# A change to a kernel

A Trainium2 kernel in raw Bass. Each change is traced through the code before it is run; then its result is given, and at the end why.

## The inputs

From the reference program:

~~~python
D_MODEL = 1024
BATCH = 1
SEQ = 1024
DEPTH = 1
CHUNK = 64
D_RNN = 1280
N_LRU_BLOCKS = 16
LRU_BLOCK = D_RNN // N_LRU_BLOCKS
CONV_WIDTH = 4
LRU_C = 8.0
N_HEADS = 16
N_KV_HEADS = 4
HEAD_DIM = 64
Q_GROUP = N_HEADS // N_KV_HEADS
WINDOW = 128
WINDOW_CHUNKS = WINDOW // CHUNK
D_ATTN = N_HEADS * HEAD_DIM
D_KV = N_KV_HEADS * HEAD_DIM
D_FF = ((-(-8 * D_MODEL // 3)) + 255) // 256 * 256
RMS_EPS = 1e-6
IN_SPLITS = [D_RNN, D_RNN, D_ATTN, D_KV, D_KV, D_MODEL, D_MODEL]
D_IN = sum(IN_SPLITS)
kernel_name = "hybrid_rglru_swa_sink_alibi_sandwich"
_drawn_inputs = setup_inputs
def setup_inputs(seed: int = 0) -> dict:
    key = jax.random.key(seed)
    ks = jax.random.split(key, 24)
    f32 = jnp.float32
    L = DEPTH
    def nrm(k, shape, fan_in):
        return jax.random.normal(k, shape, f32) * (fan_in ** -0.5)
    def gain(k, shape):
        return 1.0 + 0.05 * jax.random.normal(k, shape, f32)
    u = jax.random.uniform(ks[9], (L, D_RNN), f32, 0.9, 0.999)
    a0 = u ** (1.0 / LRU_C)
    lru_lambda = jnp.log(a0) - jnp.log1p(-a0)
    return {
        "x": jax.random.normal(ks[0], (BATCH, SEQ, D_MODEL), f32),
        "norm_pre_mix": gain(ks[1], (L, D_MODEL)),
        "w_in": nrm(ks[2], (L, D_MODEL, D_IN), D_MODEL),
        "conv_w": nrm(ks[3], (L, CONV_WIDTH, D_RNN), CONV_WIDTH),
        "conv_b": 0.02 * jax.random.normal(ks[4], (L, D_RNN), f32),
        "w_rg": nrm(ks[5], (L, N_LRU_BLOCKS, LRU_BLOCK, LRU_BLOCK), LRU_BLOCK),
        "b_rg": 0.02 * jax.random.normal(ks[6], (L, D_RNN), f32),
        "w_ig": nrm(ks[7], (L, N_LRU_BLOCKS, LRU_BLOCK, LRU_BLOCK), LRU_BLOCK),
        "b_ig": 0.02 * jax.random.normal(ks[8], (L, D_RNN), f32),
        "lru_lambda": lru_lambda,
        "attn_sinks": 0.5 * jax.random.normal(ks[10], (L, N_HEADS), f32),
        "w_lru_br": nrm(ks[11], (L, D_RNN, D_MODEL), D_RNN),
        "w_attn_br": nrm(ks[12], (L, D_ATTN, D_MODEL), D_ATTN),
        "b_gate": 0.02 * jax.random.normal(ks[13], (L, 2 * D_MODEL), f32),
        "w_out": nrm(ks[14], (L, D_MODEL, D_MODEL), D_MODEL),
        "norm_post_mix": gain(ks[15], (L, D_MODEL)),
        "norm_pre_ffn": gain(ks[16], (L, D_MODEL)),
        "w_ffn_gate": nrm(ks[17], (L, D_MODEL, D_FF), D_MODEL),
        "w_ffn_up": nrm(ks[18], (L, D_MODEL, D_FF), D_MODEL),
        "w_ffn_down": nrm(ks[19], (L, D_FF, D_MODEL), D_FF),
        "norm_post_ffn": gain(ks[20], (L, D_MODEL)),
    }
def setup_inputs(seed=0):
    import zlib
    import numpy as np
    out = dict(_drawn_inputs(seed))
    spreads = {}
    factors = {'b_rg': 8.0, 'b_ig': 8.0, 'b_gate': 8.0}
    for name, (base, spread) in spreads.items():
        noise = np.random.default_rng([zlib.crc32(name.encode()), seed]).standard_normal(out[name].shape)
        drawn = base * np.exp(spread * noise) if base else spread * noise
        out[name] = __import__('jax').numpy.asarray(drawn.astype(out[name].dtype))
    for name, factor in factors.items():
        out[name] = (out[name] * factor).astype(out[name].dtype)
    return out
~~~

## The kernel

This version passes the check below. Parts that the changes do not touch are left out, as marked.

~~~python
from contextlib import ExitStack
import numpy as np
import concourse.bass as bass
from concourse import mybir
F32 = mybir.dt.float32
F32R = mybir.dt.float32r
ACT = mybir.ActivationFunctionType
ALU = mybir.AluOpType
AX_X = mybir.AxisListType.X
P = 128
D = 1024
KD = D // P
SEQ = 1024
T = 512
HALVES = SEQ // T
D_RNN = 1280
KR = D_RNN // P
# ... lines 18 to 20 left out
HEADS, KV_HEADS, HD = 16, 4, 64
GRP = HEADS // KV_HEADS
D_KV = KV_HEADS * HD
PAIRS = KV_HEADS // 2
# ... lines 25 to 29 left out
LRU_C = 8.0
MASKED = -1e30
RING = 4
CAP = 4 * P
UNIT = [4, 4]
GATE = [3, 3]
L_HEAD = UNIT + UNIT
# ... lines 37 to 42 stand in the diff
DOWN = [4, 4, 4, 4, 3, 3]
MIX_STAGES = [("head", L_HEAD, 2), ("step", L_STEP, 2), ("tail", L_TAIL, 1), ("v", V_BLOCKS, 1),
              ("q", UNIT, KD), ("a", A_STEP, KD), ("b", B_STEP, KD), ("o", UNIT, KD)]
FFN_STAGES = [("f", F_STEP, KF), ("d", DOWN, KD)]
def stage_bases(stages, base):
    out = {}
    for name, sizes, groups in stages:
        out[name] = base
        base += len(sizes) * groups
    return out, base
BASE = []
_n = 0
for _h in range(HALVES):
    _b, _n = stage_bases(MIX_STAGES, _n)
    BASE.append(_b)
for _h in range(HALVES):
    _b, _n = stage_bases(FFN_STAGES, _n)
    BASE[_h].update(_b)
# ... lines 61 to 63 left out
for _name, _w in [("g_pre_mix", KD), ("g_post_mix", KD), ("g_pre_ffn", KD), ("g_post_ffn", KD),
                  ("conv_w", TAPS * KR), ("conv_b", KR), ("lam", KR), ("sink", 8),
                  ("b_rg", KR), ("b_ig", KR), ("b_gate_lru", KD), ("b_gate_attn", KD)]:
# ... lines 67 to 73 left out
def build(nc, x_d, par_d, alibi_d, eye_d, w_d, x1_d, out_d):
    with ExitStack() as ctx:
        cursor = [0]
        def at(name, shape, dt, offset=None):
            size = 4 * int(np.prod(shape[1:]))
            size = (size + 31) // 32 * 32
            if offset is None:
                offset = cursor[0]
                cursor[0] += size
            return nc.alloc_sbuf_tensor_at(name, shape, dt, offset=offset + sbuf0)
        def sem(name):
            return ctx.enter_context(nc.semaphore(name))
        sbuf0 = (nc.sbuf_base + 31) // 32 * 32
        w_raw = at("w_raw", [P, RING, CAP], F32)
        w_hi = at("w_hi", [P, RING, CAP], F32R)
        w_lo = at("w_lo", [P, RING, CAP], F32R)
        par = at("par", [P, N_PARAMS], F32)
        half_b = at("half_b", [P, N_PARAMS - HALVED], F32)
        sp = at("sp", [P, 4, KR], F32)
        sp2 = at("sp2", [P, KR], F32)
# ... lines 94 to 97 left out
        u_carry = at("u_carry", [P, KR, TAPS - 1], F32)
        h_carry = at("h_carry", [P, KR], F32)
# ... lines 100 to 102 left out
        acc_lo = at("acc_lo", [P, T], F32R, cursor[0])
        sq = at("sq", [P, T], F32)
        acc_hi_a = at("acc_hi_a", [P, T], F32R, cursor[0])
        rstd_a = at("rstd_a", [P, T], F32)
        acc_hi_b = at("acc_hi_b", [P, T], F32R, cursor[0])
        rstd_b = at("rstd_b", [P, T], F32)
        reg_t = cursor[0]
# ... lines 110 to 114 left out
        reg_h = cursor[0]
# ... lines 116 to 119 left out
        reg_b = cursor[0]
        lru_hi = at("lru_hi", [P, KR, T], F32R)
        lru_lo = at("lru_lo", [P, KR, T], F32R)
        mg_hi = at("mg_hi", [P, KD, T], F32R, reg_b)
        mg_lo = at("mg_lo", [P, KD, T], F32R, reg_b + 4 * KD * T)
        reg_c = cursor[0]
        q_hi = at("q_hi", [P, KD // 2, 2 * T], F32R)
        q_lo = at("q_lo", [P, KD // 2, 2 * T], F32R)
        uc_hi = at("uc_hi", [P, 4, T], F32R, reg_c)
        uc_lo = at("uc_lo", [P, 4, T], F32R, reg_c + 16 * T)
        uc = at("uc", [P, 4, T], F32, reg_c + 32 * T)
        gy = at("gy", [P, 4, T], F32, reg_c + 48 * T)
        reg_p = cursor[0]
        prob = at("prob", [P, 8, 2 * CH], F32)
        pt_hi = at("pt_hi", [P, 8, 2 * CH], F32R)
        pt_lo = at("pt_lo", [P, 8, 2 * CH], F32R)
        g_r = at("g_r", [P, T], F32, reg_p)
        g_a = at("g_a", [P, T], F32, reg_p + 4 * T)
        g_i = at("g_i", [P, T], F32, reg_p + 8 * T)
        g_h = at("g_h", [P, T], F32, reg_p + 12 * T)
# ... lines 140 to 146 stand in the diff
        f_lo = at("f_lo", [P, KF, T], F32R, reg_b + 4 * KF * T)
        assert reg_b + 8 * KF * T <= cursor[0]
        assert sbuf0 + cursor[0] <= nc.sbuf_usable_end, (sbuf0 + cursor[0], nc.sbuf_usable_end)
        ps = ctx.enter_context(nc.psum_tensor("ps", [P, 8, 512], F32))
        BK_STAT = 3
        BK_RSTD = 4
        BK_U, BK_Y = (0, 1), (2, 6)
        BK_K = (1, 0)
# ... lines 155 to 160 stand in the diff
        alibi_loaded = sem("alibi_loaded")
        xs_loaded = [sem(f"xs_loaded{i}") for i in range(2)]
        x1_stored, out_stored = sem("x1_stored"), sem("out_stored")
        w_hi_made, w_lo_made = sem("w_hi_made"), sem("w_lo_made")
        blocks_done = sem("blocks_done")
        prep_act, prep_dve, zeroed = sem("prep_act"), sem("prep_dve"), sem("zeroed")
        squared, summed, stat_mm, dev_made, rstd_made = (
            sem("squared"), sem("summed"), sem("stat_mm"), sem("dev_made"), sem("rstd_made"))
        acc_hi_made, acc_lo_made = sem("acc_hi_made"), sem("acc_lo_made")
        table_in = sem("table_in")
        summed_0 = sem("summed_0")
        diag_made, spread, rstd_copied = sem("diag_made"), sem("spread"), sem("rstd_copied")
        normed, h_hi_made, h_lo_made = sem("normed"), sem("h_hi_made"), sem("h_lo_made")
        u_ctx, u_copied, tap0, taps, uc_hi_made, uc_lo_made = (
            sem("u_ctx"), sem("u_copied"), sem("tap0"), sem("taps"), sem("uc_hi_made"),
            sem("uc_lo_made"))
        r_made, i_made, th_made, exp_made, root_made, a_made, gelu_made, lru_hi_made = (
            sem("r_made"), sem("i_made"), sem("th_made"), sem("exp_made"), sem("root_made"),
            sem("a_made"), sem("gelu_made"), sem("lru_hi_made"))
        iu_made, loss_made, amp_made, b_made, scanned, h_kept, lru_made, lru_lo_made = (
            sem("iu_made"), sem("loss_made"), sem("amp_made"), sem("b_made"), sem("scanned"),
            sem("h_kept"), sem("lru_made"), sem("lru_lo_made"))
        kept_hi, kept_lo = sem("kept_hi"), sem("kept_lo")
        kd_zeroed, kd_hi_made, kd_lo_made = sem("kd_zeroed"), sem("kd_hi_made"), sem("kd_lo_made")
        k_hi_made, k_lo_made, v_hi_made, v_lo_made = (
            sem("k_hi_made"), sem("k_lo_made"), sem("v_hi_made"), sem("v_lo_made"))
        q_hi_made, q_lo_made = sem("q_hi_made"), sem("q_lo_made")
        qk_done, biased, maxed, exped, probed, pt_done, pt_hi_made, pt_lo_made, pv_done = (
            sem("qk_done"), sem("biased"), sem("maxed"), sem("exped"), sem("probed"),
            sem("pt_done"), sem("pt_hi_made"), sem("pt_lo_made"), sem("pv_done"))
        pv_parted, pv_summed = sem("pv_parted"), sem("pv_summed")
        ao_hi_made, ao_lo_made = sem("ao_hi_made"), sem("ao_lo_made")
        ga_made, lru_part = sem("ga_made"), sem("lru_part")
        gb_made, attn_part, merged, mg_hi_made, mg_lo_made = (
            sem("gb_made"), sem("attn_part"), sem("merged"), sem("mg_hi_made"), sem("mg_lo_made"))
        row_out = sem("row_out")
        silu_made, f_made, f_hi_made, f_lo_made = (
            sem("silu_made"), sem("f_made"), sem("f_hi_made"), sem("f_lo_made"))
        scaled, added = sem("scaled"), sem("added")
        pool_scaled, pool_added = sem("pool_scaled"), sem("pool_added")
        waits_closed = sem("waits_closed")
        def wait_pos(eng, s, value):
            if not isinstance(value, int) or value > 0:
                eng.wait_ge(s, value)
# ... lines 205 to 211 left out
            return q[:, bass.ds(pair, 1), :].rearrange("p o (c j t) -> p (o c) j t", j=2, t=CH)[:, :, j, :]
        def v_whole(v, a):
            return v[:, 4 * a + 1:4 * a + 4:2]
        def v_out(a):
            return ps[:, BK_V[2 * a]:BK_V[2 * a] + 2, 0:D_KV].rearrange("p b (g d) -> p b g d", d=HD)
        def rd(ap):
# ... lines 218 to 223 stand in the diff
            return rstd_b if n in (1, 3, 5) else rstd_a
        block = ctx.enter_context(nc.Block())
        @block.sync
        def _(sp_eng):
            def load(dram, g, sizes, n):
                off = 0
                for b, size in enumerate(sizes):
                    wait_pos(sp_eng, w_lo_made, n + b - RING + 1)
# ... lines 232 to 243 stand in the diff
                        load(dram, first, sizes2, base + first * len(sizes2))
                    elif n_it > first:
                        with sp_eng.Fori(first, n_it) as g:
                            load(dram, g, sizes2, g * len(sizes2) + base)
            for t in range(KD):
                sp_eng.dma_start(rows[:, t, :], x_d[0][t]).then_inc(x0_loaded[t], 16)
            sp_eng.dma_start(par[:], par_d).then_inc(par_loaded, 16)
            sp_eng.dma_start(eye[:], eye_d).then_inc(par_loaded, 16)
            for h in range(HALVES):
                stream(MIX_STAGES, BASE[h])
            for h in range(HALVES):
                stream(FFN_STAGES, BASE[h])
        @block.gpsimd
        def _(pool):
# ... lines 258 to 260 left out
            nc.gpsimd.memset(rd(k_hi[:, :, 0:CH]), 0.0).then_inc(zeroed, 1)
            nc.gpsimd.memset(rd(k_lo[:, :, 0:CH]), 0.0).then_inc(zeroed, 1)
            nc.gpsimd.memset(rd(v_hl[0:CH, 0, :, :]), 0.0).then_inc(zeroed, 1)
            def split(sizes, n, turn):
                for b, size in enumerate(sizes):
                    s, w = b % RING, slice(0, size * P)
                    pool.wait_ge(w_loaded[s], (turn + b // RING + 1) * 16)
                    wait_pos(pool, blocks_done, n + b - RING + 1)
                    own_wait(pool)
                    nc.gpsimd.tensor_scalar(w_hi[:, s, w], w_raw[:, s, w], 1.0, 0.0,
                                            ALU.mult, ALU.add).then_inc(w_hi_made, 1)
# ... lines 272 to 283 stand in the diff
                        split(sizes2, 0, 0)
                    if n_it - first == 1:
                        split(sizes2, base + first * len(sizes2), base // RING + first * turns)
                    elif n_it > first:
# ... lines 288 to 294 stand in the diff
            pool.wait_ge(row_out, 2 * KD * 4)
            for i, t in enumerate(range(DVE_LAST, KD)):
                nc.gpsimd.tensor_tensor(rows[:, t, :], rows[:, t, :], rstd_b[:], ALU.mult)\
                    .then_inc(pool_scaled, 1)
                pool.wait_ge(x1_all_loaded, 16 * KD)
                pool.wait_ge(pool_scaled, i + 1)
                nc.gpsimd.tensor_tensor(rows[:, t, :], rows[:, t, :], x1_all[:, t, :], ALU.add)\
                    .then_inc(pool_added, 1)
        @block.tensor
        def _(pe):
            mm = nc.tensor.matmul
            def project(bank, n, slot, sizes, hi, lo, ready=None, tiles=None, inner=None,
                        inner_at=0):
                total, k = sum(sizes), 0
                out = ps[:, bank, :] if isinstance(bank, int) else ps[:, bass.ds(bank, 1), :]
                for b, size in enumerate(sizes):
                    pe.wait_ge(w_lo_made, n + b + 1)
                    s = (slot + b) % RING
                    for q in range(size):
                        if ready:
                            pe.wait_ge(ready[0], ready[1] + k + 1)
                        w = slice(q * P, (q + 1) * P)
                        kk = tiles[k] if tiles else k
                        if hi is q_hi:
                            x_hi, x_lo = q_tile(hi, kk // 2, kk % 2), q_tile(lo, kk // 2, kk % 2)
                        elif isinstance(kk, int):
                            x_hi, x_lo = hi[:, kk, :], lo[:, kk, :]
                        else:
                            x_hi, x_lo = hi[:, bass.ds(kk, 1), :], lo[:, bass.ds(kk, 1), :]
                        mm(out, w_hi[:, s, w], x_hi, start=(k == 0), stop=False)
                        mm(out, w_hi[:, s, w], x_lo, start=False, stop=False)
                        last = mm(out, w_lo[:, s, w], x_hi, start=False,
                                  stop=(k == total - 1))
                        k += 1
                    last.then_inc(blocks_done, 1)
                    if inner and b == inner_at:
                        inner()
            def narrow_sum(part, start, stop):
                for m in range(T // P):
                    last = mm(ps[:, m, 0:2], part[:, m * P:(m + 1) * P], ones[:, 0:2],
                              start=start, stop=stop)
                if stop:
                    last.then_inc(stat_mm, 1)
            def spread_rstd(done):
                pe.wait_ge(diag_made, done)
                mm(ps[:, BK_RSTD, :], ones[:], rstd_a[:], start=True, stop=True).then_inc(spread, 1)
            def stat_sum(n):
                pe.wait_ge(acc_hi_made, n + 1)
                pe.wait_ge(acc_lo_made, n)
                wait_pos(pe, dev_made, n)
# ... lines 345 to 360 stand in the diff
                for b in range(2):
                    for u, bank in enumerate((BK_U[j], BK_Y[j])):
                        pe.wait_ge(w_lo_made, n + 2 * b + u + 1)
                        for q in range(4):
                            k, w = 4 * b + q, slice(q * P, (q + 1) * P)
                            if ready:
                                pe.wait_ge(h_lo_made, KD * h + k + 1)
                            s = 2 * b + u
                            mm(ps[:, bank, :], w_hi[:, s, w], h_hi[:, k, :], start=(k == 0), stop=False)
                            mm(ps[:, bank, :], w_hi[:, s, w], h_lo[:, k, :], start=False, stop=False)
                            last = mm(ps[:, bank, :], w_lo[:, s, w], h_hi[:, k, :], start=False,
                                      stop=(k == KD - 1))
                        last.then_inc(blocks_done, 1)
            def recurrent(h):
                for j in range(2):
                    head(h, j, j == 0)
                if h:
                    stat_sum(2)
                for j in range(2, KR):
# ... lines 380 to 400 stand in the diff
                    pe.wait_ge(w_lo_made, n_v + b + 1)
                    for m in range(4):
                        out = ps[:, BK_V[m], 0:D_KV]
                        for q in range(2):
                            k = 2 * b + q
                            w = slice(q * D_KV, (q + 1) * D_KV)
                            t = slice(m * P, (m + 1) * P)
                            mm(out, h_hi[:, k, t], w_hi[:, b, w], start=(k == 0), stop=False)
                            mm(out, h_lo[:, k, t], w_hi[:, b, w], start=False, stop=False)
                            last = mm(out, h_hi[:, k, t], w_lo[:, b, w], start=False, stop=(k == KD - 1))
                    last.then_inc(blocks_done, 1)
                pe.wait_ge(k_hi_made, PAIRS * (h + 1))
                pe.wait_ge(k_lo_made, PAIRS * (h + 1))
                for t in range(2):
                    project(t, n_q + 2 * t, 2 * t, UNIT, h_hi, h_lo)
                with pe.Fori(1, 4) as it:
                    for q in range(2):
                        t = it * 2 + q
                        pe.wait_ge(q_lo_made, t + (KD * h - 1))
                        project(q, t * 2 + n_q, 2 * q, UNIT, h_hi, h_lo)
            def scores(h, c):
# ... lines 422 to 425 left out
                cq = slice(c * P, (c + 1) * P)
                for p in range(PAIRS):
                    for b in range(2):
                        out = ps[:, BK_S + p, b * 4 * CH:(b + 1) * 4 * CH]
                        t = 2 * p + b
                        mm(out, q_hi[:, t, cq], kd_hi[:, p, :, :], start=True, stop=False)
                        mm(out, q_hi[:, t, cq], kd_lo[:, p, :, :], start=False, stop=False)
                        last = mm(out, q_lo[:, t, cq], kd_hi[:, p, :, :], start=False, stop=True)
                last.then_inc(qk_done, 1)
            def turn_probs(h, c):
# ... lines 436 to 438 left out
                for i in range(8):
                    last = nc.tensor.transpose(ps[:, BK_PT + i // 4, (i % 4) * P:(i % 4 + 1) * P],
                                               prob[:, i, :], eye[:])
                last.then_inc(pt_done, 1)
            def weigh_values(h, c):
# ... lines 444 to 446 left out
                for half in range(2):
                    for p in range(PAIRS):
                        out = ps[:, BK_PV + half, p * 256:(p + 1) * 256]
                        v = v_hl[:, c, 2 * p + half, :]
                        t = slice(4 * p + half, 4 * p + half + 3, 2)
                        mm(out, v, pt_hi[:, t, :], start=True, stop=False)
                        last = mm(out, v, pt_lo[:, t, :], start=False, stop=True)
                last.then_inc(pv_done, 1)
            def attention(h):
                pe.wait_ge(q_lo_made, KD * (h + 1) - 1)
                for c in range(NCH):
                    n = BASE[h]["a"] + 8 * c
                    if c == 0:
# ... lines 460 to 464 left out
                        project(0, n, 0, A_STEP[:4], h_hi, h_lo, inner=begin, inner_at=2)
                        pe.wait_ge(lru_lo_made, KR * (h + 1))
                    else:
                        scores(h, c)
                        pe.wait_ge(ga_made, NCH * h + c)
                        if c == 1:
                            pe.wait_ge(r_made, KR * (h + 1))
                            pe.wait_ge(i_made, KR * (h + 1))
                            project(0, n, 0, A_STEP[:4], h_hi, h_lo, inner=lambda: turn_probs(h, 0),
# ... lines 474 to 476 left out
                        else:
                            project(0, n, 0, A_STEP[:4], h_hi, h_lo)
                        weigh_values(h, c - 1)
                        pe.wait_ge(lru_part, NCH * h + c)
                    project(1, n + 4, 0, A_STEP[4:], lru_hi, lru_lo)
                    if c:
                        turn_probs(h, c)
            def attn_branch(h):
                base = BASE[h]["b"]
                pe.wait_ge(ga_made, NCH * (h + 1))
                project(0, base, 0, UNIT, h_hi, h_lo, inner=lambda: weigh_values(h, NCH - 1),
# ... lines 488 to 491 left out
                project(1, base + 2, 2, UNIT, q_hi, q_lo)
                with pe.Fori(1, KD) as c:
                    pe.wait_ge(gb_made, c + KD * h)
                    project(0, c * 4 + base, 0, UNIT, h_hi, h_lo)
                    pe.wait_ge(attn_part, c + KD * h)
                    project(1, c * 4 + (base + 2), 2, UNIT, q_hi, q_lo)
            def out_tiles(base, sizes, hi, lo, bank0, bank1, ready):
                for t in range(2):
                    pe.wait_ge(*(bank1 if t else bank0))
                    project(t, base + len(sizes) * t, len(sizes) * t, sizes, hi, lo,
                            None if t else ready[:2])
                pe.wait_ge(dev_made, ready[2])
                with pe.Fori(1, KD // 2) as it:
                    for q in range(2):
                        t = it * 2 + q
                        project(t, t * len(sizes) + base, len(sizes) * q, sizes, hi, lo)
            def ffn_up(h):
                base = BASE[h]["f"]
                for t in range(2):
# ... lines 511 to 514 left out
                    project(0, base + 4 * t, 0, UNIT, h_hi, h_lo,
# ... lines 516 to 520 left out
                    project(1, base + 4 * t + 2, 2, UNIT, h_hi, h_lo)
                stat_sum(6 if h else 4)
                with pe.Fori(2, KF) as t:
                    pe.wait_ge(silu_made, t + KF * h)
                    project(0, t * 4 + base, 0, UNIT, h_hi, h_lo)
                    pe.wait_ge(f_made, t + KF * h)
                    project(1, t * 4 + (base + 2), 2, UNIT, h_hi, h_lo)
            pe.wait_ge(zeroed, 6)
            with pe.Fori(0, WARM_UP) as _:
                mm(ps[:, 7, 0:P], ones[:], ones[:], start=True, stop=True)
# ... lines 531 to 533 left out
            for h in range(HALVES):
# ... lines 535 to 539 left out
                out_tiles(BASE[h]["o"], UNIT, mg_hi, mg_lo, (gb_made, KD * (h + 1)),
                          (attn_part, KD * (h + 1)), (mg_lo_made, KD * h, 2 + 2 * h))
            for h in range(HALVES):
# ... lines 543 to 545 left out
                out_tiles(BASE[h]["d"], DOWN, f_hi, f_lo, (silu_made, KF * (h + 1)),
# ... lines 547 to 554 left out
        def _(act):
# ... lines 556 to 575 left out
            def conv_in(h, j, done, q, bank=0):
                J = j + KR * h
                act.wait_ge(blocks_done, done)
                wait_pos(act, taps, J * 3)
# ... lines 580 to 582 left out
                act.wait_ge(u_ctx, J + 1)
                own_wait(act)
                fn(u_carry[:, bass.ds(j, 1), :], ps[:, bank, T - TAPS + 1:T], ACT.Copy)\
                    .then_inc(u_copied, 1)
                act.wait_ge(u_copied, J * 2 + 1)
                own_wait(act)
                fn(uc[:, q, :], u_raw[:, 0:T], ACT.Identity, bias=col("conv_b", j),
                   scale=col("conv_w", j)).then_inc(tap0, 1)
# ... lines 591 to 596 stand in the diff
                own_wait(act)
                fn(g_r[:], ps[:, 4, :], ACT.Tanh, bias=half_col("b_rg", j), scale=0.5)\
                    .then_inc(r_made, 1)
                fn(g_i[:], ps[:, 5, :], ACT.Tanh, bias=half_col("b_ig", j), scale=0.5)\
                    .then_inc(i_made, 1)
                act.wait_ge(r_made, J + 1)
                own_wait(act)
# ... lines 604 to 607 left out
            def gate_root(h, j):
                J = j + KR * h
                act.wait_ge(th_made, J + 1)
                fn(g_s[:], g_r[:], ACT.Sqrt).then_inc(root_made, 1)
            def gelu(h, j, done, q, bank=2):
                J = j + KR * h
                act.wait_ge(blocks_done, done)
                fn(gy[:, q, :], ps[:, bank, :], ACT.Gelu_apprx_tanh).then_inc(gelu_made, 1)
            def decay(h, j):
                act.wait_ge(amp_made, j + KR * h + 1)
                act.wait_ge(loss_made, j + KR * h + 1)
                fn(g_a[:], g_r[:], ACT.Identity, bias=one_ap, scale=-1.0).then_inc(a_made, 1)
            def lru_out_hi(h, j):
                act.wait_ge(lru_made, j + KR * h + 1)
                own_wait(act)
                fn(lru_hi[:, bass.ds(j, 1), :], g_h[:], ACT.Copy).then_inc(lru_hi_made, 1)
            def recurrent(h):
                for j in range(2):
# ... lines 626 to 631 stand in the diff
                else:
                    lam = par[:, PARAMS["lam"]:PARAMS["lam"] + KR]
                    fn(sp[:, 0, :], lam, ACT.Abs).then_inc(prep_act, 1)
                    act.wait_ge(prep_act, 1)
                    fn(sp[:, 1, :], sp[:, 0, :], ACT.Exp, scale=-1.0).then_inc(prep_act, 1)
                    act.wait_ge(prep_dve, PREP_STEPS)
                for q in range(2):
                    load_xs(2 * h, q, x_d[1 - h])
                for j in range(2, KR):
                    n = 6 * (j - 2) + BASE[h]["step"]
                    conv_in(h, j, n + 2, j % 4)
                    if j > 2:
                        lru_out_hi(h, j - 3)
                    gate_fns(h, j - 2, n + 2)
# ... lines 646 to 651 stand in the diff
                own_wait(act)
                for half in range(2):
                    r = slice(64 * half, 64 * half + 64)
                    fn(kd_hi[r, :, half, :], rd(k_hi[r, :, bass.ds(c * CH, 2 * CH)]), ACT.Copy)\
                        .then_inc(kd_hi_made, 1)
            def shift_v(h):
                act.wait_ge(v_hi_made, 4 * h + 2)
                fn(v_hi[CH:P, 0:NCH:2], rd(v_hi[0:CH, 1:NCH + 1:2]), ACT.Copy)\
                    .then_inc(v_hi_made, 1)
                fn(v_hi[0:CH, 2:NCH + 1:2], rd(v_hi[CH:P, 1:NCH + 1:2]), ACT.Copy)\
                    .then_inc(v_hi_made, 1)
            def kvq(h):
                n, n_q = BASE[h]["tail"], BASE[h]["q"]
                if h:
                    act.wait_ge(pv_done, NCH)
                    fn(k_hi[:, :, 0:CH], rd(k_hi[:, :, T:T + CH]), ACT.Copy).then_inc(kept_hi, 1)
                    fn(v_hi[0:CH, 0], rd(v_hi[0:CH, NCH]), ACT.Copy).then_inc(kept_hi, 1)
# ... lines 669 to 671 left out
                for p in range(PAIRS):
                    act.wait_ge(blocks_done, n + 4 * p + 2)
# ... lines 674 to 683 left out
                act.wait_ge(blocks_done, BASE[h]["v"] + 4)
                for a in range(2):
                    fn(v_whole(v_hi, a), v_out(a), ACT.Copy).then_inc(v_hi_made, 1)
                act.wait_ge(lru_lo_made, KR * (h + 1))
                def pair(it, more):
                    for q in range(2):
                        t = it * 2 + q
                        act.wait_ge(blocks_done, t * 2 + (n_q + 2))
# ... lines 692 to 708 left out
            def attention(h):
# ... lines 710 to 715 left out
                def gate(c, C):
                    act.wait_ge(blocks_done, c * 8 + (BASE[h]["a"] + 4))
# ... lines 718 to 721 left out
                def out_hi(c, C):
                    act.wait_ge(pv_done, C + 1)
                    own_wait(act)
                    fn(pv_part[0:HD, :], ps[HD:P, BK_PV, :], ACT.Copy).then_inc(pv_parted, 1)
                    fn(pv_part[HD:P, :], ps[0:HD, BK_PV + 1, :], ACT.Copy).then_inc(pv_parted, 1)
# ... lines 727 to 753 left out
            def attn_branch(h):
                def tile(c, C):
                    act.wait_ge(blocks_done, c * 4 + (BASE[h]["b"] + 2))
# ... lines 757 to 769 left out
            def row_tile(n, t, done):
                act.wait_ge(blocks_done, done)
# ... lines 772 to 780 left out
            def rows_out(n, base, size, between):
                for t in range(2):
                    row_tile(n, t, base + size * (t + 1))
# ... lines 784 to 829 left out
            for h in range(HALVES):
                def tile(t, F):
                    act.wait_ge(blocks_done, t * 4 + (BASE[h]["f"] + 2))
# ... lines 833 to 862 left out
                if h == 0:
# ... lines 864 to 866 left out
                    act.wait_ge(blocks_done, BASE[0]["d"])
                    normed_stream(3, 5, x1_d[1])
                else:
                    act.wait_ge(out_stored, 16 * KD)
                    act.wait_ge(blocks_done, BASE[1]["d"])
# ... lines 872 to 888 left out
        def _(dve):
# ... lines 890 to 894 left out
            def split_acc(n):
                dve.wait_ge(acc_hi_made, n + 1)
                dve.wait_ge(summed, sum_base(n + 1))
                tt(acc_lo[:], acc[:], rd(acc_hi_of(n)[:]), ALU.subtract).then_inc(acc_lo_made, 1)
            def add_square(n, t, sem_value):
                dve.wait_ge(*sem_value)
                dve.wait_ge(summed, t + (sum_base(n) + 1))
                tt(acc[:], acc[:], sq[:], ALU.add).then_inc(summed, 1)
# ... lines 903 to 922 left out
            def conv(h, j, q):
                J = j + KR * h
                dve.wait_ge(tap0, J + 1)
                for k in range(1, TAPS):
                    if k > 1:
                        dve.wait_ge(taps, J * 3 + (k - 1))
                    stt(uc[:, q, :], u_raw[:, k:k + T], col("conv_w", j + KR * k), uc[:, q, :],
                        ALU.mult, ALU.add).then_inc(taps, 1)
            def conv_lo(h, j, q):
                J = j + KR * h
                dve.wait_ge(uc_hi_made, J + 1)
                tt(uc_lo[:, q, :], uc[:, q, :], rd(uc_hi[:, q, :]), ALU.subtract)\
                    .then_inc(uc_lo_made, 1)
            def recurrence(h, j, q):
                J = j + KR * h
                dve.wait_ge(i_made, J + 1)
                stt(g_i[:], g_i[:], 1.0, uc[:, q, :], ALU.add, ALU.mult).then_inc(iu_made, 1)
                dve.wait_ge(exp_made, J + 1)
                dve.wait_ge(root_made, J + 1)
                stt(g_r[:], g_a[:], 1.0, g_r[:], ALU.add, ALU.mult).then_inc(loss_made, 1)
                stt(g_s[:], g_a[:], 1.0, g_s[:], ALU.add, ALU.mult).then_inc(amp_made, 1)
                dve.wait_ge(amp_made, J + 1)
                dve.wait_ge(iu_made, J + 1)
                stt(g_i[:], g_s[:], 0.5, g_i[:], ALU.mult, ALU.mult).then_inc(b_made, 1)
                dve.wait_ge(b_made, J + 1)
                dve.wait_ge(a_made, J + 1)
                nc.vector.tensor_tensor_scan(g_h[:], g_a[:], g_i[:], h_carry[:, bass.ds(j, 1)],
                                             ALU.mult, ALU.add).then_inc(scanned, 1)
                dve.wait_ge(scanned, J + 1)
                own_wait(dve)
                nc.vector.tensor_copy(h_carry[:, bass.ds(j, 1)], g_h[:, T - 1:T]).then_inc(h_kept, 1)
                dve.wait_ge(gelu_made, J + 1)
                dve.wait_ge(h_kept, J + 1)
                tt(g_h[:], g_h[:], gy[:, q, :], ALU.mult).then_inc(lru_made, 1)
            def lru_out_lo(h, j):
                J = j + KR * h
                dve.wait_ge(lru_hi_made, J + 1)
                dve.wait_ge(lru_made, J + 1)
                tt(lru_lo[:, bass.ds(j, 1), :], g_h[:], rd(lru_hi[:, bass.ds(j, 1), :]), ALU.subtract)\
                    .then_inc(lru_lo_made, 1)
            def recurrent(h):
# ... lines 964 to 972 left out
                for kd in (kd_hi, kd_lo):
                    for half in range(2):
                        r = slice(64 * half, 64 * half + 64)
                        nc.vector.memset(rd(kd[r, :, 1 - half, :]), 0.0).then_inc(kd_zeroed, 1)
# ... lines 977 to 989 left out
            def kvq(h):
                if h:
                    dve.wait_ge(pv_done, NCH)
                    nc.vector.tensor_copy(k_lo[:, :, 0:CH], rd(k_lo[:, :, T:T + CH])).then_inc(kept_lo, 1)
                    nc.vector.tensor_copy(v_lo[0:CH, 0], rd(v_lo[0:CH, NCH])).then_inc(kept_lo, 1)
# ... lines 995 to 1001 left out
                for p in range(PAIRS):
                    dve.wait_ge(k_hi_made, PAIRS * h + p + 1)
                    tt(k_lo[:, p, CH:CH + T], ps[:, BK_K[p], :], rd(k_hi[:, p, CH:CH + T]),
                       ALU.subtract).then_inc(k_lo_made, 1)
# ... lines 1006 to 1013 left out
                with dve.Fori(0, KD // 2) as it:
                    for q in range(2):
                        t = it * 2 + q
                        dve.wait_ge(q_hi_made, t + (KD * h + 1))
                        tt(q_tile(q_lo, it, q), ps[:, q, :].rearrange("p (c t) -> p c t", t=CH),
                           rd(q_tile(q_hi, it, q)), ALU.subtract).then_inc(q_lo_made, 1)
# ... lines 1020 to 1022 left out
            def attention(h):
# ... lines 1024 to 1026 left out
                def softmax_in(C):
                    dve.wait_ge(qk_done, C + 1)
                    wait_pos(dve, pt_done, C)
                    stt(prob[:], S, HD ** -0.5, alibi[:], ALU.mult, ALU.add).then_inc(biased, 1)
# ... lines 1031 to 1035 left out
                    tt(stat[:, 1, :], sink, stat[:, 0, :], ALU.subtract).then_inc(maxed, 1)
                    ts(stat[:, 2, :], stat[:, 0, :], -1.0, None, ALU.mult).then_inc(maxed, 1)
                def softmax_out(C):
                    dve.wait_ge(exped, C * 9 + 9)
                    tt(stat[:, 3, :], stat[:, 3, :], stat[:, 4, :], ALU.add).then_inc(probed, 1)
# ... lines 1041 to 1043 left out
                    tt(prob[:], prob[:], stat[:, 5, :].rearrange("p (i o) -> p i o", o=1)
                       .broadcast_to([P, 8, 2 * CH]), ALU.mult).then_inc(probed, 1)
                def out_sum(C):
                    for half in range(2):
                        r = slice(HD * half, HD * half + HD)
                        dve.wait_ge(pv_parted, C * 2 + (half + 1))
# ... lines 1050 to 1058 left out
                def chunk(c, C, more=True):
# ... lines 1060 to 1073 left out
                    dve.wait_ge(blocks_done, c * 8 + (BASE[h]["a"] + 8))
# ... lines 1075 to 1079 left out
                    tt(pt_lo[:], PT, rd(pt_hi[:]), ALU.subtract).then_inc(pt_lo_made, 1)
# ... lines 1081 to 1089 left out
            def attn_branch(h):
                def tile(c, C):
                    dve.wait_ge(gb_made, C + 1)
                    dve.wait_ge(blocks_done, c * 4 + (BASE[h]["b"] + 4))
# ... lines 1094 to 1096 left out
                    tt(tmp[:, 1, :], tmp[:, 1, :], rows[:, bass.ds(c, 1), :], ALU.add).then_inc(merged, 1)
                    dve.wait_ge(mg_hi_made, C + 1)
                    stt(mg_lo[:, bass.ds(c, 1), :], tmp[:, 1, :], 0.5, rd(mg_hi[:, bass.ds(c, 1), :]),
                        ALU.mult, ALU.subtract).then_inc(mg_lo_made, 1)
# ... lines 1101 to 1114 left out
            def add_norm(n, gain, a0, s, it, q):
                c = it * 2 + q
                stt(rows[:, bass.ds(c, 1), :], rows[:, bass.ds(c, 1), :], col(gain, c), rstd_of(n)[:],
                    ALU.mult, ALU.mult).then_inc(scaled, 1)
# ... lines 1119 to 1124 left out
            def prepare():
                dve.wait_ge(par_loaded, 32)
                done = [0]
                def step(ins):
# ... lines 1129 to 1176 left out
            for h in range(HALVES):
                def tile(t, F):
                    dve.wait_ge(silu_made, F + 1)
                    dve.wait_ge(blocks_done, t * 4 + (BASE[h]["f"] + 4))
                    if not isinstance(F, int) or F:
                        dve.wait_ge(f_lo_made, F)
                    tt(tmp[:, 1, :], ps[:, 1, :], tmp[:, 0, :], ALU.mult).then_inc(f_made, 1)
                    dve.wait_ge(f_hi_made, F + 1)
                    dve.wait_ge(f_made, F + 1)
                    tt(f_lo[:, bass.ds(t, 1), :], tmp[:, 1, :], rd(f_hi[:, bass.ds(t, 1), :]),
                       ALU.subtract).then_inc(f_lo_made, 1)
# ... lines 1188 to 1214 left out
            for t in range(DVE_LAST):
                tt(rows[:, t, :], rows[:, t, :], rstd_b[:], ALU.mult).then_inc(scaled, 1)
                dve.wait_ge(x1_all_loaded, 16 * KD)
                dve.wait_ge(scaled, 3 * KD + t + 1)
                tt(rows[:, t, :], rows[:, t, :], x1_all[:, t, :], ALU.add).then_inc(added, 1)
# ... lines 1220 to 1223 left out
def weight_streams(w_in, w_rg, w_ig, w_lru_br, w_attn_br, w_out, w_gate, w_up, w_down):
# ... lines 1225 to 1229 left out
    def gate(w, j):
# ... lines 1231 to 1233 left out
        first, last = (1, 3) if j == 0 else (0, 2) if j in (4, 9) else (0, 3)
# ... lines 1235 to 1256 left out
def score_heads():
    p = np.arange(P)[:, None]
    i = np.arange(8)[None, :]
    pair, b, half = i // 4, i // 2 % 2, i % 2
# ... lines 1261 to 1269 left out
def kernel(**inputs):
# ... lines 1271 to 1292 left out
    dram = {k: nc.dram_tensor(k, v.shape, F32, kind="ExternalInput").ap() for k, v in arrays.items()}
# ... lines 1294 to 1300 left out
~~~

## The check

Each version is built for the chip and then run in the instruction-level simulator with its race detector on. The run must end, and the outputs must be finite and agree with the reference within bounds. A version can fail by a data race, a semaphore race, a deadlock, NaN or inf, wrong values, a read of memory that it has not written, or a refusal by the build. The simulator fills memory that was never written with NaN and refuses most reads of bytes that still belong to an earlier tile. The race detector takes semaphore waits and drains, with what follows from them, as order. Queue order serves between TensorE's matmuls and transposes, except in the row-tile case below; on another engine it does not order a compute instruction's write after an earlier compute instruction's read, whatever the distance. It also counts as data races, when nothing orders them, two engines on one PSUM bank and 32-partition quadrant, reads included; two matmuls from different row tiles of one tiling mode into one bank and quadrant; and two Pool instructions in which different Q7 cores both read or both write the same 16 partitions, the cores being counted from each operand's start partition. A wait on an engine's compute instruction covers its earlier compute instructions. Most reads of SBUF or PSUM bytes last written under another tensor's name are refused, padding included.

## Change 1, to the kernel above

~~~diff
--- before.py
+++ after.py
@@ -37,6 +37,8 @@
 L_STEP = UNIT + [2, 2] + UNIT + (UNIT + GATE + UNIT) * 3
 L_TAIL = UNIT + [3, 3] + UNIT + [2, 2]
 V_BLOCKS = [4, 4, 4, 4]
+MIXED = (1, 2, 3, 6, 7, 8)
+GATED = {"step": 0, "tail": 8}
 A_STEP = [2, 2, 2, 2] + [3, 3, 2, 2]
 B_STEP = UNIT + UNIT
 F_STEP = UNIT + UNIT
@@ -140,7 +142,10 @@
         u_raw = at("u_raw", [P, TAPS - 1 + T], F32, reg_p + 16 * T)
         k_hi = at("k_hi", [P, PAIRS, CH + T], F32R)
         k_lo = at("k_lo", [P, PAIRS, CH + T], F32R)
+        reg_v = cursor[0]
         v_hl = at("v_hl", [P, NCH + 1, KV_HEADS, 2 * HD], F32R)
+        mix_hi = at("mix_hi", [P, 3, T], F32R, reg_v + 4 * KV_HEADS * 2 * HD)
+        mix_lo = at("mix_lo", [P, 3, T], F32R, reg_v + 4 * (KV_HEADS * 2 * HD + 3 * T))
         v_hi, v_lo = v_hl[:, :, :, 0:HD], v_hl[:, :, :, HD:2 * HD]
         g_s = at("g_s", [P, T], F32)
         f_hi = at("f_hi", [P, KF, T], F32R, reg_b)
@@ -155,6 +160,7 @@
         BK_V = (2, 3, 6, 7)
         BK_S, BK_PT, BK_PV = 2, 4, 6
         w_loaded = [sem(f"w_loaded{i}") for i in range(RING)]
+        mix_loaded, mix_made = sem("mix_loaded"), sem("mix_made")
         par_loaded = sem("par_loaded")
         x0_loaded = [sem(f"x0_loaded{t}") for t in range(KD)]
         x1_all_loaded = sem("x1_all_loaded")
@@ -218,6 +224,9 @@
             return ap.bitcast(F32)
         def sum_base(n):
             return (KD + 1) * (n - 1)
+        def mixes_to(h, j):
+            each = [sum(to in MIXED for to in (t - 1, t + 1)) for t in range(KR)]
+            return 32 * (sum(each) * h + sum(each[:j + 1]))
         def acc_hi_of(n):
             return acc_hi_b if n in (1, 3, 5) else acc_hi_a
         def rstd_of(n):
@@ -232,12 +241,37 @@
                     sp_eng.dma_start(w_raw[:, b % RING, 0:size * P],
                                      dram[g, :, off:off + size * P]).then_inc(w_loaded[b % RING], 16)
                     off += size * P
+            def load_gates(dram, g, sizes, n, i0):
+                off, i, half = 0, i0, slice(0, P // 2)
+                for b, size in enumerate(sizes):
+                    s = b % RING
+                    wait_pos(sp_eng, w_lo_made, n + b - RING + 1)
+                    if size == 4:
+                        sp_eng.dma_start(w_raw[:, s, 0:CAP], dram[g, :, off:off + CAP])\
+                            .then_inc(w_loaded[s], 16)
+                    elif i in MIXED:
+                        sp_eng.dma_start(w_raw[0:P // 2, s, P:2 * P],
+                                         dram[g, 0:P // 2, off + 2 * P:off + 3 * P]).then_inc(mix_loaded, 16)
+                        sp_eng.dma_start(w_raw[P // 2:P, s, P:2 * P],
+                                         dram[g, P // 2:P, off:off + P]).then_inc(mix_loaded, 16)
+                        sp_eng.dma_start(w_raw[:, s, 0:P], dram[g, :, off + P:off + 2 * P])\
+                            .then_inc(w_loaded[s], 16)
+                    else:
+                        at0 = off + (size - 2) * P
+                        sp_eng.dma_start(w_raw[:, s, 0:2 * P], dram[g, :, at0:at0 + 2 * P])\
+                            .then_inc(w_loaded[s], 16)
+                    off += size * P
+                    i += size < 4 and sizes[b - 1] < 4
             def stream(stages, bases):
                 for name, sizes, groups in stages:
                     per = 1 if len(sizes) % RING == 0 else 2
                     sizes2, dram, base = sizes * per, w_d[name], bases[name]
                     n_it = groups // per
                     first = 1 if base == 0 else 0
+                    if name in GATED:
+                        for g in range(groups):
+                            load_gates(dram, g, sizes, base + g * len(sizes), GATED[name] + 4 * g)
+                        continue
                     if first:
                         load(dram, 0, sizes2, 0)
                     if n_it - first == 1:
@@ -272,12 +306,31 @@
                     pool.wait_ge(w_hi_made, n + b + 1)
                     nc.gpsimd.tensor_tensor(w_lo[:, s, w], w_raw[:, s, w], rd(w_hi[:, s, w]),
                                             ALU.subtract).then_inc(w_lo_made, 1)
-            def stream(stages, bases):
+            def split_gates(sizes, n, i0, h):
+                i = i0
+                for b, size in enumerate(sizes):
+                    s, w = b % RING, slice(0, (4 if size == 4 else 2) * P)
+                    pool.wait_ge(w_loaded[s], (n // RING + b // RING + 1) * 16)
+                    if size < 4 and i in MIXED:
+                        k = 2 * (len(MIXED) * h + MIXED.index(i)) + (sizes[b - 1] < 4)
+                        pool.wait_ge(mix_loaded, 32 * (k + 1))
+                    pool.wait_ge(blocks_done, n + b - RING + 1)
+                    nc.gpsimd.tensor_scalar(w_hi[:, s, w], w_raw[:, s, w], 1.0, 0.0,
+                                            ALU.mult, ALU.add).then_inc(w_hi_made, 1)
+                    pool.wait_ge(w_hi_made, n + b + 1)
+                    nc.gpsimd.tensor_tensor(w_lo[:, s, w], w_raw[:, s, w], rd(w_hi[:, s, w]),
+                                            ALU.subtract).then_inc(w_lo_made, 1)
+                    i += size < 4 and sizes[b - 1] < 4
+            def stream(stages, bases, h=0):
                 for name, sizes, groups in stages:
                     per = 1 if len(sizes) % RING == 0 else 2
                     sizes2, base = sizes * per, bases[name]
                     n_it = groups // per
                     first = 1 if base == 0 else 0
+                    if name in GATED:
+                        for g in range(groups):
+                            split_gates(sizes, base + g * len(sizes), GATED[name] + 4 * g, h)
+                        continue
                     assert base % RING == 0 and len(sizes2) % RING == 0
                     turns = len(sizes2) // RING
                     if first:
@@ -288,7 +341,7 @@
                         with pool.Fori(first, n_it) as g:
                             split(sizes2, g * len(sizes2) + base, g * turns + base // RING)
             for h in range(HALVES):
-                stream(MIX_STAGES, BASE[h])
+                stream(MIX_STAGES, BASE[h], h)
             for h in range(HALVES):
                 stream(FFN_STAGES, BASE[h])
             pool.wait_ge(rstd_copied, 1)
@@ -345,16 +398,30 @@
                 wait_pos(pe, biased, NCH * min((n + 1) // 2, HALVES))
                 mm(ps[:, BK_STAT, :], ones_r[:], acc_hi_of(n)[:], start=True, stop=False)
                 mm(ps[:, BK_STAT, :], ones_r[:], acc_lo[:], start=False, stop=True).then_inc(stat_mm, 1)
-            def gates(h, j, n, size, slot, q, first=None):
+            def gates(h, j, n, slot):
                 J = j + KR * h
-                last_tile = size == 2 and first is None
-                pe.wait_ge(uc_lo_made, J + (1 if last_tile else 2))
-                if last_tile:
+                pe.wait_ge(uc_lo_made, J + (1 if j == KR - 1 else 2))
+                if j == KR - 1:
                     pe.wait_ge(r_made, J)
                     pe.wait_ge(i_made, J)
-                tiles = first or [(q + d) % 4 for d in (-1, 0, 1)][:size]
+                if j in MIXED:
+                    pe.wait_ge(mix_made, mixes_to(h, j + 1))
+                tiles = [(j + d) % 4 for d in ((0, 1) if j in (0, 5) else (-1, 0))]
                 for g in range(2):
-                    project(4 + g, n + g, slot + g, [size], uc_hi, uc_lo, tiles=tiles)
+                    s, out = (slot + g) % RING, ps[:, 4 + g, :]
+                    pe.wait_ge(w_lo_made, n + g + 1)
+                    for k in range(2):
+                        if j not in MIXED:
+                            x_hi, x_lo = uc_hi[:, tiles[k], :], uc_lo[:, tiles[k], :]
+                        elif k == 0:
+                            x_hi, x_lo = uc_hi[:, j % 4, :], uc_lo[:, j % 4, :]
+                        else:
+                            x_hi, x_lo = mix_hi[:, j % 3, :], mix_lo[:, j % 3, :]
+                        w = slice(k * P, (k + 1) * P)
+                        mm(out, w_hi[:, s, w], x_hi, start=(k == 0), stop=False)
+                        mm(out, w_hi[:, s, w], x_lo, start=False, stop=False)
+                        last = mm(out, w_lo[:, s, w], x_hi, start=False, stop=(k == 1))
+                    last.then_inc(blocks_done, 1)
             def head(h, j, ready):
                 n = BASE[h]["head"] + 4 * j
                 wait_pos(pe, row_out, 2 * (BK_Y[j] + 1) * h)
@@ -380,21 +447,17 @@
                     n, slot = 6 * (j - 2) + BASE[h]["step"], 6 * (j - 2)
                     wait_pos(pe, u_copied, (j + KR * h) * 2)
                     project(0, n, slot, UNIT, h_hi, h_lo)
-                    i = j - 2
-                    if i in (0, 4):
-                        gates(h, i, n + 2, 2, slot + 2, 0, [(i - (i > 0)) % 4, (i + (i == 0)) % 4])
-                    else:
-                        gates(h, i, n + 2, 3, slot + 2, i)
+                    gates(h, j - 2, n + 2, slot + 2)
                     wait_pos(pe, gelu_made, j + KR * h)
                     project(2, n + 4, slot + 4, UNIT, h_hi, h_lo)
             def kvq(h):
                 n, n_v, n_q = BASE[h]["tail"], BASE[h]["v"], BASE[h]["q"]
                 wait_pos(pe, row_out, 2 * KD * h)
                 project(BK_K[0], n, 0, UNIT, h_hi, h_lo)
-                gates(h, 8, n + 2, 3, 2, 0)
+                gates(h, 8, n + 2, 2)
                 pe.wait_ge(u_copied, 2 * KR * (h + 1))
                 project(BK_K[1], n + 4, 0, UNIT, h_hi, h_lo)
-                gates(h, 9, n + 6, 2, 2, 1)
+                gates(h, 9, n + 6, 2)
                 pe.wait_ge(gelu_made, KR * (h + 1))
                 pe.wait_ge(dev_made, 3 if h else 1)
                 for b in range(4):
@@ -591,6 +654,13 @@
             def conv_hi(h, j, q):
                 act.wait_ge(taps, (j + KR * h) * 3 + 3)
                 fn(uc_hi[:, q, :], uc[:, q, :], ACT.Copy).then_inc(uc_hi_made, 1)
+            def mix(h, j):
+                if j + 1 in MIXED or j - 1 in MIXED:
+                    act.wait_ge(uc_lo_made, j + KR * h + 1)
+                for to, r in ((j - 1, slice(0, P // 2)), (j + 1, slice(P // 2, P))):
+                    if to in MIXED:
+                        act.dma_start(mix_hi[r, to % 3, :], uc_hi[r, j % 4, :]).then_inc(mix_made, 16)
+                        act.dma_start(mix_lo[r, to % 3, :], uc_lo[r, j % 4, :]).then_inc(mix_made, 16)
             def gate_fns(h, j, n):
                 J = j + KR * h
                 act.wait_ge(blocks_done, n + 2)
@@ -626,6 +696,7 @@
                     done = BASE[h]["head"] + 4 * j
                     conv_in(h, j, done + 3, j, BK_U[j])
                     conv_hi(h, j, j)
+                    mix(h, j)
                     gelu(h, j, done + 4, j, BK_Y[j])
                 if h:
                     deviation(2)
@@ -646,6 +717,7 @@
                     conv_hi(h, j, j % 4)
                     gate_root(h, j - 2)
                     decay(h, j - 2)
+                    mix(h, j)
                     gelu(h, j, n + 6, j % 4)
             def keys(c, C):
                 wait_pos(act, qk_done, C)
~~~

### Trace

Step 1. The hunks, in order.
- Constants: `MIXED` (tiles 1, 2, 3, 6, 7, 8) and `GATED` (stages step and tail).
- SBUF: `mix_hi` and `mix_lo`, each [P, 3, T] F32R, laid over `v_hl`; `reg_v` marks its start.
- Semaphores: `mix_loaded`, `mix_made`.
- `mixes_to`: a cumulative count for `mix_made`.
- Sync: `load_gates` fills `w_raw` with two tiles per gate block, in one DMA or three; step leaves the dynamic loop.
- Pool: `split_gates` splits those blocks into `w_hi` and `w_lo`; `stream` takes `h`.
- PE: `gates` uses two K tiles, banks 4 and 5; its callers change.
- Act: `mix` issues DMAs from `uc_hi`/`uc_lo` to the mix buffers, called after `conv_hi`.

Step 2. Overlay. The shapes give CH = 64 and NCH = 8. One `v_hl` slot is 4*128*4 = 2048 bytes and the tensor has nine slots, 18432 bytes. `mix_hi` covers 2048..8192 and `mix_lo` covers 8192..14336, which is slots 1 to 6. Slot 0 (the Pool memset) and slot 8 (copied to slot 0 in half 1) are untouched. No SBUF is added. Are slots 1 to 6 rewritten under the `v_hl` name before they are read? `v_whole` writes slots 1, 3, 5, 7 on all partitions, and `shift_v` writes both halves of slots 2, 4, 6 from odd slots. That covers the hi part; the lo counterpart lies in left-out lines.

Step 3. Does the half 1 mix overwrite values still being read? PE issues `weigh_values(0, 7)` in `attn_branch(0)`, before `head(1, 0)`. Act waits `blocks_done` for that head in `conv_in` before `mix(1, 0)`, and a wait on PE covers its earlier matmuls. In the other direction, gates(h, 8) precedes the v blocks on PE, and Act writes slots 1 to 6 of v only after `blocks_done` reaches v + 4. The reuse is ordered.

Step 4. Which weights are kept? Blocks are 80 wide. The previous tile contributes 128j mod 80 rows: 48, 16, 64 for j = 1, 2, 3 and 48, 16, 64 for j = 6, 7, 8; all fit in rows 64:128. The next tile contributes 64, 16, 48, and again 64, 16, 48, all within rows 0:64. For the mixed case, `w_raw[0:P // 2, s, P:2 * P]` takes the third stored tile and the upper half takes the first, while `w_raw[:, s, 0:P]` takes the middle one. `mix` sends rows 0:64 of source j to j-1 and rows 64:128 to j+1, so operand and weight agree. For j = 5, size 3 gives `at0 = off + P`, tiles 5 and 6, matching d = (0, 1). For j = 0 size 2 holds tiles 0 and 1; for 4 and 9 it holds the previous and own tile. The values are right.

Step 5. Indices. L_STEP has 24 blocks; gates are at b = 2,3, 8,9, 14,15, 20,21, in ring slots 2,3, 0,1, 2,3, 0,1. PE's `slot + 2` for j = 2, 3, 4 is 2, 8, 14, that is slots 2, 0, 2. The tail gates are at b = 2,3 and 6,7, slots 2,3. `i` rises only on the second block of a pair, so i = 0, 1, 2, 3, then 4 to 7 in group 1, then 8, 9. Step base 8 and tail base 56 divide by 4. All match.

Step 6. `mix_made`. Each destination gets two 16-increments per source, and source counts are 1,1,2,1,1,1,1,2,1,1 = 12, so 384 per half. gates(0, 1) waits mixes_to(0, 2) = 32*4 = 128. Could source 3 supply part of it? `mix(h, 3)` comes after `gate_fns(h, 1)` on Act, which waits `blocks_done` for gates(1), which itself follows the wait. The middle case, gates(6), waits sources up to 7, and mix(8) follows gate_fns(6). The last, gates(8), waits mixes_to(h, 9), with nothing further in flight. Every wait asks for all the DMAs that can be in flight, so this semaphore is sound.

Step 7. Reuse of slots. Destination 6 shares mix slot 0 with destination 3; `mix(h, 5)` follows gate_fns(3), which waits for the matmuls reading it. `uc_hi[:, j % 4]` is rewritten at `conv_hi(j + 4)`, after gate_fns(j + 2). For j = 2 and 3, where gates(4) and gates(5) do not wait on `mix_made`, the earlier gates(3) waits for all sources up to 4. The DMA reads are finished. Its sources are also complete when issued, since `act.wait_ge(uc_lo_made, ...)` follows DVE's wait on `uc_hi_made`.

Step 8. Now the loader's semaphore. For a mixed block Sync issues two DMAs with `.then_inc(mix_loaded, 16)` and one on `w_loaded[s]`. Pool waits `w_loaded[s]` and then `pool.wait_ge(mix_loaded, 32 * (k + 1))`. The first mixed pair is gate i = 1 in step group 0, b = 8 and 9, absolute blocks 16 and 17, slots 0 and 1; k = 0 and 1. Pool wants 32 for block 16 and 64 for block 17.

Can block 17's DMAs be in flight while Pool waits for 32? Sync's guard for block 17 is `w_lo_made >= 17 - 4 + 1 = 14`, meaning blocks 0 to 13 are split. Pool reaches block 16's wait with `w_lo_made` at 16. Hence the guard for block 17 is already open, and nothing makes Sync hold it until Pool has passed the wait for 32.

So four 16-increments may be in flight on `mix_loaded`: two from block 16 and two from block 17. Taken by itself, the value 32 could come from a mixture of partial engine completions.

Step 9. Does another line order them? `w_loaded[0]` reaching its value shows that block 16's middle-tile DMA landed. It was issued after the two half-tile DMAs, but the Trainium skill's DMA page says completion is not FIFO per issuing engine and that two in-flight DMAs sharing one semaphore can satisfy a wait before the first has landed. The `blocks_done` wait concerns PE. Whether the wait on `w_loaded[0]` closes this is left open.
If it does not, Pool's `tensor_scalar` over `w_raw[:, 0, 0:2P]` may read a half tile still being written. The same question arises at every first block of a mixed pair. For the second block of a pair (64) the next mixed block is 22, whose guard is 19; Pool waiting on 17 has made only 17, so that wait is sound.

Step 10. Remaining places. PE in `gates` waits `w_lo_made` for each block, and gates(9) still waits `r_made` and `i_made`. Banks 4 and 5 get `start` at k == 0 and `stop` at k == 1. Mix DMAs copy F32R to F32R, with no cast, and SBUF is a legal DMA target on the Act queue. No cycle appears: sources up to j+1 are mixed in iteration j+1, before PE's gates(j).

Step 11. The weighing. Overlay, arithmetic, slots and `mix_made` hold. The suspected fault is `mix_loaded`: one counter shared by both gate blocks of a pair, waited on at a partial total while the other block's increments are unordered with the wait. It is expected in half 0, at block 16. If the gap is real, a data race on `w_raw` follows from it and is the second possibility; wrong values would need an unlucky completion order. The forecast is a semaphore race.

Verdict before the run: it fails with a semaphore race (chance of passing: 7 in 100).

### Result

The version was refused by the build.

~~~text
ValueError: only gpsimd can initiate dmas that cast (dtypes that differ, or float32r to float32r), but attempted to cast in_=AP(tensor=SBTensorHandle(name='uc_hi_85', shape=VecI64([128, 4, 512]), dtype=dt.float32r, base_partition=0, manual_sbuf_range=(154560, 162752), manual_base_name='uc_hi', donated_from=None), offset=131072, ap=[[2048, 64], [1, 512]], const_val=None, runtime_checks=(), dep_tracking_offset=None) to out=AP(tensor=SBTensorHandle(name='mix_hi_100', shape=VecI64([128, 3, 512]), dtype=dt.float32r, base_partition=0, manual_sbuf_range=(210880, 217024), manual_base_name='mix_hi', donated_from=None), offset=98816, ap=[[1536, 64], [1, 512]], const_val=None, runtime_checks=(), dep_tracking_offset=None)
  line 617, in build: @block.scalar
  line 892, in _: recurrent(h)
  line 699, in recurrent: mix(h, j)
  line 662, in mix: act.dma_start(mix_hi[r, to % 3, :], uc_hi[r, j % 4, :]).then_inc(mix_made, 16)
~~~

## Why change 1 failed

Another version passed the same check. Against the failing version (the hunks that bear on the fault; 5 others are left out):

~~~diff
--- before.py
+++ after.py
@@ -160,7 +160,8 @@
         BK_V = (2, 3, 6, 7)
         BK_S, BK_PT, BK_PV = 2, 4, 6
         w_loaded = [sem(f"w_loaded{i}") for i in range(RING)]
-        mix_loaded, mix_made = sem("mix_loaded"), sem("mix_made")
+        mix_loaded = [sem(f"mix_loaded{i}") for i in range(RING)]
+        mix_made = [sem(f"mix_made{i}") for i in range(3)]
         par_loaded = sem("par_loaded")
         x0_loaded = [sem(f"x0_loaded{t}") for t in range(KD)]
         x1_all_loaded = sem("x1_all_loaded")
@@ -251,9 +249,9 @@
                             .then_inc(w_loaded[s], 16)
                     elif i in MIXED:
                         sp_eng.dma_start(w_raw[0:P // 2, s, P:2 * P],
-                                         dram[g, 0:P // 2, off + 2 * P:off + 3 * P]).then_inc(mix_loaded, 16)
+                                         dram[g, 0:P // 2, off + 2 * P:off + 3 * P]).then_inc(mix_loaded[s], 16)
                         sp_eng.dma_start(w_raw[P // 2:P, s, P:2 * P],
-                                         dram[g, P // 2:P, off:off + P]).then_inc(mix_loaded, 16)
+                                         dram[g, P // 2:P, off:off + P]).then_inc(mix_loaded[s], 16)
                         sp_eng.dma_start(w_raw[:, s, 0:P], dram[g, :, off + P:off + 2 * P])\
                             .then_inc(w_loaded[s], 16)
                     else:
@@ -306,14 +304,15 @@
                     pool.wait_ge(w_hi_made, n + b + 1)
                     nc.gpsimd.tensor_tensor(w_lo[:, s, w], w_raw[:, s, w], rd(w_hi[:, s, w]),
                                             ALU.subtract).then_inc(w_lo_made, 1)
-            def split_gates(sizes, n, i0, h):
+            used = [0] * RING
+            def split_gates(sizes, n, i0):
                 i = i0
                 for b, size in enumerate(sizes):
                     s, w = b % RING, slice(0, (4 if size == 4 else 2) * P)
                     pool.wait_ge(w_loaded[s], (n // RING + b // RING + 1) * 16)
                     if size < 4 and i in MIXED:
-                        k = 2 * (len(MIXED) * h + MIXED.index(i)) + (sizes[b - 1] < 4)
-                        pool.wait_ge(mix_loaded, 32 * (k + 1))
+                        used[s] += 1
+                        pool.wait_ge(mix_loaded[s], 32 * used[s])
                     pool.wait_ge(blocks_done, n + b - RING + 1)
                     nc.gpsimd.tensor_scalar(w_hi[:, s, w], w_raw[:, s, w], 1.0, 0.0,
                                             ALU.mult, ALU.add).then_inc(w_hi_made, 1)
@@ -659,8 +658,8 @@
                     act.wait_ge(uc_lo_made, j + KR * h + 1)
                 for to, r in ((j - 1, slice(0, P // 2)), (j + 1, slice(P // 2, P))):
                     if to in MIXED:
-                        act.dma_start(mix_hi[r, to % 3, :], uc_hi[r, j % 4, :]).then_inc(mix_made, 16)
-                        act.dma_start(mix_lo[r, to % 3, :], uc_lo[r, j % 4, :]).then_inc(mix_made, 16)
+                        act.dma_start(rd(mix_hi[r, to % 3, :]), rd(uc_hi[r, j % 4, :])).then_inc(mix_made[to % 3], 16)
+                        act.dma_start(rd(mix_lo[r, to % 3, :]), rd(uc_lo[r, j % 4, :])).then_inc(mix_made[to % 3], 16)
             def gate_fns(h, j, n):
                 J = j + KR * h
                 act.wait_ge(blocks_done, n + 2)
~~~

The build stops at `act.dma_start(mix_hi[r, to % 3, :], uc_hi[r, j % 4, :])`, on the Act queue. Both tensors are allocated as `F32R`, and no `rd()` is applied. The deciding rule is in the message: only gpsimd may initiate DMAs that cast, and float32r to float32r counts as a cast. The Trainium skill's DMA page gives the reason: a float32r source is read as float32, so a float32r destination always casts, and casting belongs to SWDGE, issued from GpSimd.

The refusal comes at the first mix DMA traced. In `recurrent(h)`, `mix(h, 0)` skips `to` = -1 and reaches `to` = 1. The printed access patterns agree: 64 partitions of 512 elements, source offset 131072 = 64 * 2048 (partition 64, tile 0), destination offset 98816 = 64 * 1536 + 512 (partition 64, slot 1). The `mix_lo` line beneath has the same defect.

The repair wraps source and destination of both DMAs in `rd(...)`, which is `ap.bitcast(F32)`. Both sides are then float32, so the transfer is a plain copy of the same bytes, which the Act queue may issue. That cures the fault rather than silencing the check, since a byte copy is all that `mix` needs.

On a chip. The build refuses this version, so no program exists and nothing reaches a chip.

The trace in hindsight. Step 10 went wrong: "Mix DMAs copy F32R to F32R, with no cast". Equal dtype names were taken to mean no cast. The printed `at("mix_hi", ..., F32R, ...)`, the `F32R` of `uc_hi`, the bare slices in `mix` and the DMA page's float32r sentence would have shown the refusal before any run. It also precedes every fault that needs a simulator.

The suspicion of steps 8 and 9 was not run. Pool waits for 32 at block 16 while block 17's guard, 14, is already met, so four increments of 16 may share `mix_loaded`. The passing version does not have it. It keeps one `mix_loaded[s]` per ring slot, and the next use of a slot waits for `w_lo_made` of the block that used it before. The trace's error was to rank this suspected run-time fault above an unchecked build rule. The counts in step 6 (12 sources, 128, 384) recount correctly.

To carry over. When a change adds a DMA on the Act or Sync queue between float32r tensors, check whether both sides are bitcast to float32; matching float32r dtypes still count as a cast, which only gpsimd may issue. Check build rules for each new instruction before ranking races.
